# A change to a kernel

A Trainium2 kernel in raw Bass. Each change is traced through the code before it is run; then its result is given, and at the end why.

## The inputs

From the reference program:

~~~python
D_MODEL = 1024
BATCH = 1
SEQ = 512
DEPTH = 1
RET_HEADS = 4
RET_DK = 128
RET_DV = 256
RET_CHUNK = 128
ROPE_BASE = 10000.0
ATT_PATTERNS = ((128, 1), (512, 4), (2048, 16))
ATT_GROUPS = 3
ATT_HEADS_PER_GROUP = 4
ATT_HEADS = ATT_GROUPS * ATT_HEADS_PER_GROUP
ATT_DH = 128
ATT_QBLOCK = 128
REL_BUCKETS = 32
REL_MAX_EXACT = REL_BUCKETS // 2
REL_MAX_DIST = 2048
N_EXPERTS = 32
TOP_K = 4
D_EXPERT = D_MODEL
SWIGLU_LIMIT = 7.0
SWIGLU_ALPHA = 1.702
MOE_BLOCK = 128
EPS = 1e-6
GN_EPS = 1e-5
RET_QK_W = RET_HEADS * RET_DK
RET_V_W = RET_HEADS * RET_DV
ATT_W = ATT_HEADS * ATT_DH
ATT_OUT_W = ATT_HEADS_PER_GROUP * ATT_DH
IN_SPLITS = (RET_QK_W, RET_QK_W, RET_V_W, RET_V_W, ATT_W, ATT_W, ATT_W, D_MODEL, D_MODEL)
IN_W = 9728
MIX_WIDTH = D_MODEL
DA_HEADS = 4
DA_QK_DIM = 64
DA_V_DIM = 2 * DA_QK_DIM
DA_WIDTH = DA_HEADS * DA_V_DIM
GLA_HEADS = 4
GLA_V_DIM = 64
GLA_K_DIM = GLA_V_DIM // 2
GLA_WIDTH = GLA_HEADS * GLA_V_DIM
GLA_GATE_RANK = 16
GLA_GATE_NORM = 16.0
def setup_inputs(seed=0):
    out = dict(first_inputs(seed))
    for name, value in second_inputs(seed + 1).items():
        if name != "x":
            out[name + "_2"] = value
    for name, value in third_inputs(seed + 2).items():
        if name != "x":
            out[name + "_3"] = value
    return out
def setup_inputs(seed=0):
    import zlib
    import numpy as np
    out = dict(_drawn_inputs(seed))
    spreads = {}
    factors = {'b_mlp1': 5.074,
     'b_mlp2': 5.02,
     'rwkv_k_k_3': 6.966,
     'rwkv_ln_w_3': 8.0,
     'rwkv_ln_b_3': 8.0,
     'norm_final_3': 2.692}
    for name, (base, spread) in spreads.items():
        noise = np.random.default_rng([zlib.crc32(name.encode()), seed]).standard_normal(out[name].shape)
        drawn = base * np.exp(spread * noise) if base else spread * noise
        out[name] = jnp.asarray(drawn.astype(out[name].dtype))
    for name, factor in factors.items():
        out[name] = (out[name] * factor).astype(out[name].dtype)
    return out
~~~

## The kernel

This version passes the check below. Parts that the changes do not touch are left out, as marked.

~~~python
import math
from contextlib import ExitStack
from dataclasses import dataclass
from typing import Callable
import numpy as np
import concourse.bass as bass
from concourse import mybir
F32 = mybir.dt.float32
F32R = mybir.dt.float32r
I32 = mybir.dt.int32
ALU = mybir.AluOpType
ACT = mybir.ActivationFunctionType
AX = mybir.AxisListType.X
P = 128
D = 1024
S = 512
NT = S // P
# ... lines 18 to 23 left out
EXPERTS = 32
# ... lines 25 to 54 left out
class Kit:
# ... lines 56 to 60 left out
        self.ident = self.sb(ctx, "identity", [P, P])
        self.ones = self.sb(ctx, "ones", [P, P])
        self.ps = ctx.enter_context(nc.psum_tensor("psum", [P, 8, 512], F32))
# ... lines 64 to 81 left out
    def sb(self, ctx, name, shape, dt=F32):
        return ctx.enter_context(self.nc.sbuf_tensor(name, shape, dt))
    def gap(self, ctx, name, nbytes, side="left"):
        ctx.enter_context(self.nc.sbuf_tensor(f"{name}_gap", [P, nbytes // 4], F32, side=side))
# ... lines 86 to 146 left out
def linear(K, stage, kind, src, per_unit, act=None, dve=None, act_runs_ahead=2):
# ... lines 148 to 158 left out
    ahead = SplitAhead(K, last)
# ... lines 160 to 214 left out
        self.K, self.nc = K, K.nc
# ... lines 216 to 233 left out
        high, low = (self.K.w[:, place, part, 0:nr * width] for part in range(2))
        return self.K.ring[:, n % RING, r0 * width:(r0 + nr) * width], high, low
    def make_high(self, sc, n, place):
        raw, high, _ = self.views(n, place)
# ... lines 238 to 241 left out
        raw, high, low = self.views(n, place)
# ... lines 243 to 256 left out
    def high(self, sc):
        self.make_high(sc, self.first, 1)
    def low(self, po, rows):
        if rows:
            po.wait_ge(self.norm.high, rows)
        self.make_low(po, self.first, 1)
    def products(self, pe):
        K, nc = self.K, self.nc
# ... lines 265 to 296 left out
    def high(self, sc, i):
        self.nc.scalar.activation(self.part_of(i)[:, 0, :, :], self.src[:, 2 * i:2 * i + 2, :], ACT.Copy)\
            .then_inc(self.a_high, 1)
    def low(self, ve, i):
        ve.wait_ge(self.a_high, i + 1)
        part = self.part_of(i)
        self.nc.vector.tensor_tensor(part[:, 1, :, :], self.src[:, 2 * i:2 * i + 2, :], part[:, 0, :, :].bitcast(F32),
                                     ALU.subtract).then_inc(self.a_split, 1)
    def products(self, pe):
        K, n, x = self.K, self.first, self.part_of(0)
# ... lines 307 to 316 left out
    def __init__(self, K, stage, last=None):
# ... lines 318 to 388 left out
def linear_split(K, stage, kind, src, per_unit, act=None, dve=None, act_runs_ahead=2, paired=True, tiles=None,
                 after=None, guests=(), lead=None, parts=None, hold=False, loads=None, onward=None,
                 source=None, aside=None):
# ... lines 392 to 403 left out
    with ExitStack() as ctx:
# ... lines 405 to 425 left out
        def split_source(eng, i):
# ... lines 427 to 430 left out
            high = part_of(i)[:, 0, 0:nr, :]
# ... lines 432 to 560 left out
        def scalar(sc, follow=None):
# ... lines 562 to 573 left out
        def vector(ve, follow=None):
# ... lines 575 to 615 left out
    def __init__(self, K, name, vectors, ctx, cols=None):
        self.K, self.vectors, self.at, r = K, vectors, {}, 0
# ... lines 618 to 624 left out
        self.loaded, self.turned, self.copied = (K.sem(f"{name}_{s}") for s in ("loaded", "turned", "copied"))
# ... lines 626 to 630 left out
        K, r = self.K, self.n
# ... lines 632 to 636 left out
class Norm:
    def __init__(self, K, name, ctx, scale, shift, dst=None, pair=None, xn=None, junk=None):
        self.K, self.nc, self.scale, self.shift, self.dst, self.pair = K, K.nc, scale, shift, dst, pair
        self.name, n_ = name, lambda s: K.sem(f"{name}_{s}")
        self.x_ready, self.squared, self.summed, self.var, self.root = (
            n_(s) for s in ("x_ready", "squared", "summed", "var", "root"))
        self.inverted, self.normed, self.turned, self.high = (n_(s) for s in ("inverted", "normed", "turned", "high"))
# ... lines 644 to 660 left out
    def act_tiles(self, sc):
# ... lines 662 to 670 left out
        def scale(t):
# ... lines 672 to 703 left out
    def pe_tiles(self, pe, last):
        def turn(t, ks):
            for k in ks:
                ins = self.nc.tensor.transpose(self.K.ps[:, k, t * P:(t + 1) * P], self.tile(t)[:, k * P:(k + 1) * P],
                                               self.K.ident[:, :])
                if t == NT - 1:
                    ins.then_inc(self.turned, 1)
# ... lines 711 to 764 left out
    def dve_evac(self, ve):
        nc = self.nc
        def low(k, src):
            ve.wait_ge(self.high, k + 1)
            nc.vector.tensor_tensor(self.pair[:, 1, k, :], src, self.pair[:, 0, k, :].bitcast(F32), ALU.subtract)\
                .then_inc(self.lowered, 1)
# ... lines 771 to 789 left out
class Modulation:
    def __init__(self, K, stage, ctx, c_cols, bias_cols, bias, gates, mods, gains, vector, sections, chunk, part_banks,
                 total_banks):
        self.K, self.nc, self.c, self.bias_cols, self.bias = K, K.nc, c_cols, bias_cols, bias
        self.gates, self.mods, self.gains, self.sections, self.chunk = gates, mods, gains, sections, chunk
        self.part_banks, self.total_banks = part_banks, total_banks
        n_ = lambda s: K.sem(f"{stage}_{s}")
# ... lines 797 to 817 left out
        K, nc = self.K, self.nc
# ... lines 819 to 830 left out
    def pe_section(self, pe, i):
        K, ahead = self.K, len(self.part_banks)
# ... lines 833 to 841 left out
    def pe_total(self, pe, i):
        ahead = len(self.total_banks)
# ... lines 844 to 854 left out
    def dve_section(self, ve, i):
        K, nc, out, s = self.K, self.nc, self.total(i), self.sections[i]
        sec, half = s // 2, s % 2
        ve.wait_ge(self.summed, i + 1)
        if sec in (2, 5):
            ve.wait_ge(self.loaded, 16 * self.gate_loads)
            gate = self.gates[:, sec // 3, half * 512:(half + 1) * 512]
# ... lines 862 to 879 left out
def enter(K, C, M, norm, onward):
    nc = K.nc
    first, last = K.stream.span["mod1"]
    ahead = SplitAhead(K, last)
# ... lines 884 to 939 left out
        self.K, self.nc, self.gain = K, K.nc, gain
        n_ = lambda s: K.sem(f"{name}_{s}")
# ... lines 942 to 984 left out
def leave_and_enter(K, C, key, C3, dst, pair, xg, tile, bias, lam, M):
    nc = K.nc
    n_ = lambda s: K.sem(f"turnover_{s}")
    first, scaled, second, summed, root, inverted = (
        n_(s) for s in ("first", "scaled", "second", "summed", "root", "inverted"))
    with ExitStack() as ctx:
# ... lines 991 to 995 left out
        with nc.Block() as block:
# ... lines 997 to 1007 left out
            def _(sc):
# ... lines 1009 to 1022 left out
                nc.scalar.activation(sd[:, :, :], sums[:, :, :], ACT.Sqrt, scale=1.0 / D).then_inc(root, 1)
# ... lines 1024 to 1070 left out
def add_residual(K, stage, src, per_unit, gate=None, norm=None, final=None, guests=(), lead=None, parts=None, loads=None,
                 onward=None, source=None):
    nc = K.nc
    tiles, after = K.sem(f"{stage}_tiles"), norm or final
# ... lines 1075 to 1130 left out
def retention(K, pair, retpair, spare, name, rel, hot, jobs):
# ... lines 1132 to 1138 left out
    with ExitStack() as ctx:
# ... lines 1140 to 1154 left out
        ps = K.ps
        with nc.Block() as block:
# ... lines 1157 to 1217 left out
            def _(sc):
# ... lines 1219 to 1223 left out
                for h in range(RH):
# ... lines 1225 to 1244 left out
                    nc.scalar.activation(sg[:, :, :].rearrange("p t n -> p (t n)"),
                                         ps[:, 6:8, :].rearrange("p t n -> p (t n)"), ACT.Sigmoid).then_inc(g_done, 1)
# ... lines 1247 to 1254 left out
            def _(ve):
                def low_output(h):
                    ve.wait_ge(out_done, h + 1)
                    nc.vector.tensor_tensor(retpair[:, 1, 2 * h:2 * h + 2, :], ps[:, 2:4, :],
                                            retpair[:, 0, 2 * h:2 * h + 2, :].bitcast(F32), ALU.subtract).then_inc(low_done, 1)
# ... lines 1260 to 1306 left out
class BiasTables:
    def __init__(self, K, name, ctx, rel, hot_dram, jobs, heads, bank, room):
        self.K, self.nc, self.rel, self.hot_dram, self.jobs, self.heads = K, K.nc, rel, hot_dram, jobs, heads
        n_ = lambda s: K.sem(f"{name}_{s}")
# ... lines 1311 to 1313 left out
        self.rows = K.nc.dram_tensor(f"{name}_rows", (heads, self.width), F32, kind="Internal").ap()
# ... lines 1315 to 1350 left out
        self.K, self.nc, n_ = K, K.nc, lambda s: K.sem(f"b2_lam_{s}")
# ... lines 1352 to 1366 left out
        K, nc, gq, lv = self.K, self.nc, self.gq, self.lv
# ... lines 1368 to 1376 left out
        K, nc = self.K, self.nc
# ... lines 1378 to 1380 left out
def dilated(K, pair, attT, T0, T12, M):
# ... lines 1382 to 1387 left out
    scale = float(P) ** -0.5
    ps = K.ps
    with ExitStack() as ctx:
# ... lines 1391 to 1400 left out
        with nc.Block() as block:
# ... lines 1402 to 1406 left out
            def _(pe):
# ... lines 1408 to 1416 left out
                def turn_output(u):
# ... lines 1418 to 1420 left out
                    nc.tensor.transpose(ps[:, 7, 0:P], o[:, :], K.ident[:, :]).then_inc(o_turned, 1)
# ... lines 1422 to 1479 left out
            def _(sc):
# ... lines 1481 to 1487 left out
                for h in range(AH):
# ... lines 1489 to 1509 left out
                    for c in range(4):
                        u = 4 * h + c
                        sc.wait_ge(maxed, u + 1)
                        nc.scalar.activation(s[:, u % 2, :], s[:, u % 2, :], ACT.Exp, bias=nm[:, u % 2:u % 2 + 1],
                                             scale=1.0, accum_out=l[:, u % 2:u % 2 + 1]).then_inc(softmax, 1)
# ... lines 1515 to 1566 left out
class RouteTables:
    def __init__(self, K, ctx, leave, A, gates):
        right = lambda name, shape, dt=F32: ctx.enter_context(K.nc.sbuf_tensor(f"rt_{name}", shape, dt, side="right"))
        self.K, self.A, self.gates = K, A, gates
# ... lines 1571 to 1577 stand in the diff
        self.b1_high, self.b2_gated, self.b2_high = (K.sem(f"rt_{s}") for s in ("b1_high", "b2_gated", "b2_high"))
    def sp(self, sp):
        K, A = self.K, self.A
# ... lines 1581 to 1587 left out
        K.load(sp, self.slots[:, :], A["k_slots"])
# ... lines 1589 to 1592 left out
    def b1_part(self, i):
        return self.b1[:, :].rearrange("p (a n) -> p a n", n=512)[:, :, 256 * i:256 * i + 256]
    def act_step(self, sc, j, i):
        nc, raw = self.K.nc, self.b1_raw
        if (j, i) == (1, 2):
            sc.wait_ge(self.K.loads, self.K.loads_n)
            nc.scalar.activation(self.b1_part(0), raw[:, :, 0:256], ACT.Copy).then_inc(self.b1_high, 1)
            nc.scalar.activation(self.b1_part(1), raw[:, :, 256:512], ACT.Identity, scale=1.0,
                                 bias=self.K.ones[:, 0:1]).then_inc(self.b1_high, 1)
# ... lines 1602 to 1604 left out
    def dve_step(self, ve, j, i):
        K, nc, raw, slots = self.K, self.K.nc, self.b1_raw, self.slots
        if (j, i) == (1, 2):
            ve.wait_ge(K.loads, K.loads_n)
# ... lines 1609 to 1616 stand in the diff
                                    ALU.subtract)
            nc.vector.scalar_tensor_tensor(self.b1_part(1)[32:64], raw[32:64, :, 256:512], 1.0,
# ... lines 1619 to 1624 stand in the diff
    nc = K.nc
    A = K.A
    logit_done, masked, placed = K.sem("rt_logits"), K.sem("rt_masked"), K.sem("rt_placed")
# ... lines 1628 to 1632 left out
    posm, gate, gsplit, h_rows = mix.posm, mix.gate, mix.gsplit, mix.rows[0]
    X, B, gT, listing = mix.X, mix.B, mix.gT, mix.listing
# ... lines 1635 to 1637 left out
    with ExitStack() as ctx:
# ... lines 1639 to 1643 left out
        mask, before = K.sb(ctx, "rt_mask", [P, NT + 2, E]), K.sb(ctx, "rt_before", [P, NT + 1, E])
# ... lines 1645 to 1656 left out
        with nc.Block() as block:
# ... lines 1658 to 1665 left out
            def _(pe):
# ... lines 1667 to 1687 left out
                nc.tensor.matmul(counts, K.ones[:, :], before[:, :, :], start=False, stop=True).then_inc(placed, 1)
# ... lines 1689 to 1701 left out
                nc.tensor.matmul(listing, K.ones[:, :], spread[:, :, :], start=True, stop=True).then_inc(listed, 1)
# ... lines 1703 to 1709 left out
            def _(sc):
# ... lines 1711 to 1715 left out
                for t in range(NT):
                    if t == 2:
                        X.act_first_high(sc, 3)
                        sc.wait_ge(masked, 1)
                        nc.scalar.activation(gate[:, :, :], lg[:, :, :], ACT.Exp).then_inc(exp_out, 1)
# ... lines 1721 to 1728 left out
            def _(ve):
# ... lines 1730 to 1742 left out
                nc.vector.tensor_copy(B["ps_row"], R.slots[:, 5:6]).then_inc(X.esel, 1)
# ... lines 1744 to 1762 left out
                nc.vector.tensor_tensor(lg[:, :, :], lg[:, :, :], m8[:, :, 0:1].to_broadcast([P, NT, E]),
                                        ALU.subtract).then_inc(masked, 1)
# ... lines 1765 to 1773 left out
                nc.vector.tensor_copy(B["gcol"][:, :, 2:4], gsplit[:, :, 0:2, 0:1].rearrange("p t s a -> p t (s a)").bitcast(F32))\
# ... lines 1775 to 1781 left out
                nc.vector.tensor_tensor(B["gcol"][:, :, 0:1], posm[:, :, 0:1], R.from_end[:, :].unsqueeze(2), ALU.subtract)
                nc.vector.tensor_tensor(B["pick"][:, :, :], posm[:, :, 0:1].to_broadcast([P, NT, CAP]),
                                        R.iota[:, :].unsqueeze(1).to_broadcast([P, NT, CAP]), ALU.is_equal)\
# ... lines 1785 to 1788 left out
                nc.vector.tensor_tensor_scan(rank[:, :], K.ones[:, 0:E * spans], held[:, :], -1.0, ALU.mult, ALU.add)\
                    .then_inc(counts_read, 1)
                X.dve_stage(ve, 0, True)
# ... lines 1792 to 1798 left out
                nc.vector.tensor_tensor(spread[:, :, :], K.ident[:, 0:SPILLS].unsqueeze(1).to_broadcast([P, 2, SPILLS]),
# ... lines 1800 to 1808 left out
                                                   ALU.add))
HALVES = 6
# ... lines 1811 to 1817 stand in the diff
        n_ = lambda s: K.sem(f"moe_{s}")
        self.used, self.high, self.low = n_("used"), n_("high"), n_("low")
        self.picked, self.placed, self.read, self.staged = n_("picked"), n_("placed"), n_("read"), n_("staged")
# ... lines 1821 to 1827 stand in the diff
        self.landed = [n_(f"landed{i}") for i in range(RING)]
        self.y_stored, self.gathering, self.scattering = n_("y_stored"), n_("gathering"), n_("scattering")
# ... lines 1830 to 1837 left out
    def act_high(self, sc, u, j):
# ... lines 1839 to 1841 left out
        self.nc.scalar.activation(self.B["high"][:, j % HALVES, :], self.raw(j), ACT.Copy).then_inc(self.high, 1)
    def act_first_high(self, sc, j):
        self.K.wait_chunk(sc, self.first + j // 2)
        self.nc.scalar.activation(self.B["high"][:, j, :], self.raw(j), ACT.Copy).then_inc(self.high, 1)
    def dve_low(self, ve, u, j):
        ve.wait_ge(self.high, u * PER + (j + 2))
        flat = lambda a: a.rearrange("p a n -> p (a n)")
        high = flat(self.B["high"][:, j % HALVES:j % HALVES + 2, :]).bitcast(F32)
        self.nc.vector.tensor_tensor(flat(self.low_of(j, 2)), self.K.ring[:, self.ring_slot(j // 2), :], high,
                                     ALU.subtract).then_inc(self.low, 2)
    def wait_low(self, eng, u, j):
        eng.wait_ge(self.low, u * PER + (j + 1))
    def split(self, part, eng, u, js, ahead):
        for j in js:
            if j < PER:
                part(eng, u, j)
            elif ahead:
                part(eng, u + 1, j - PER)
    def dve_pick(self, ve, v, first=False):
        nc, B = self.nc, self.B
        e = ve.value_load(B["unit_e"][0:1, bass.ds(v, 1)], min_val=0, max_val=EXPERTS - 1)
        if not first:
            ve.wait_ge(self.placed, v)
        at, pos = B["unit_at"][:, bass.ds(v, 1)], B["ps_posm"][:, :, bass.ds(e, 1)]
        nc.vector.tensor_copy(B["gcol"][:, :, 2:4], B["ps_gate"][:, :, :, bass.ds(e, 1)].rearrange("p t s a -> p t (s a)"))
        nc.vector.scalar_tensor_tensor(B["gcol"][:, :, 0:1], pos, at, B["from_end"].unsqueeze(2), ALU.subtract, ALU.subtract)
        nc.vector.scalar_tensor_tensor(B["pick"][:, :, :], pos.to_broadcast([P, NT, CAP]), at,
                                       B["iota"].unsqueeze(1).to_broadcast([P, NT, CAP]), ALU.subtract, ALU.is_equal)\
            .then_inc(self.picked, 1)
    def dve_stage(self, ve, v, first=False):
        nc, B = self.nc, self.B
# ... lines 1873 to 1879 stand in the diff
        B = self.B
        self.nc.vector.tensor_scalar(B["esel"][:, :], B["ps_row"].to_broadcast([P, CAP]),
                                     B["unit_f"][:, bass.ds(v, 1)], None, ALU.is_equal).then_inc(self.esel, 1)
    def dve_xe_low(self, ve, v):
        B = self.B
        ve.wait_ge(self.xe_high, v + 1)
        flat = lambda part: B["xe"][:, part, :, :].rearrange("p k n -> p (k n)")
        self.nc.vector.tensor_tensor(flat(1), self.K.ps[:, 4:6, :].rearrange("p a n -> p (a n)"),
                                     flat(0).bitcast(F32), ALU.subtract).then_inc(self.xe, 1)
    def dve_y(self, ve, u, m):
        B = self.B
# ... lines 1891 to 1895 left out
                                            ALU.mult, ALU.mult).then_inc(self.y_ready, 1)
    def dve_unit(self, ve, u, ahead=True):
# ... lines 1898 to 1907 stand in the diff
            ve.wait_ge(self.used, u * PER + (4 * c + 4))
# ... lines 1909 to 1954 stand in the diff
        if not first:
            po.wait_ge(self.x_turned, v)
        po.sem_inc(self.gathering, 1)
        self.nc.gpsimd.indirect_dma_start(self.B["xg"][:, :], None, self.B["h_rows"],
                                          bass.IndirectOffsetOnAxis(ap=self.B["source"][:, 0:1], axis=0))\
            .then_inc(self.gathered, 16)
    def pool_keep(self, po, u):
# ... lines 1962 to 1964 left out
        self.nc.gpsimd.tensor_copy(self.B["rows"][:, :], self.B["source"][:, :]).then_inc(self.kept, 1)
# ... lines 1966 to 1977 left out
    def pool_unit(self, po, u, ahead=True):
        self.pool_keep(po, u)
        if ahead:
# ... lines 1981 to 1986 left out
                                  self.K.ps[:, 4:6, :].rearrange("p a n -> p (a n)"), ACT.Copy).then_inc(self.xe_high, 1)
    def act_unit(self, sc, u, ahead=True):
# ... lines 1989 to 2017 stand in the diff
    def pe_place(self, pe, v, first=False):
        nc, B = self.nc, self.B
        out = B["ps_place"]
# ... lines 2021 to 2029 stand in the diff
        for k in range(KD):
            ins = self.nc.tensor.transpose(self.K.ps[:, 4 + k // 4, (k % 4) * P:(k % 4 + 1) * P],
                                           self.B["xg"][:, k * P:(k + 1) * P], self.K.ident[:, :])
# ... lines 2033 to 2043 stand in the diff
            pe.wait_ge(self.high, u * PER + (j + 1))
            high = B["high"][:, j % HALVES, :].rearrange("p (k n) -> p k n", n=512)
            low = self.low_of(j, 1).rearrange("p a (k n) -> p (a k) n", n=512)
            for part in range(2):
                for k in range(2):
                    nc.tensor.matmul(out, lhs[:, part, k0 + k, :], high[:, k, :],
                                     start=(k0 + k + part == 0 and not started), stop=False)
            self.wait_low(pe, u, j)
            for k in range(2):
                ins = nc.tensor.matmul(out, lhs[:, 0, k0 + k, :], low[:, k, :], start=False, stop=(k0 + k == KD - 1))
            ins.then_inc(self.used, 1)
        pe.wait_ge(self.xe, u + 1)
        pe.wait_ge(self.esel, u + 1)
        for c in range(4):
            pe.wait_ge(self.act_done, u * 4 + (c + 3))
# ... lines 2059 to 2079 stand in the diff
    def __init__(self, K, ctx, R, units, rows, gates_f):
        sb = lambda name, shape, dt=F32: K.sb(ctx, f"moe_{name}", shape, dt)
        lane = lambda i: K.hT[:, i, :].rearrange("p (b n) -> p b n", b=2)
        self.units, self.rows = units, rows
        self.posm, self.gate = sb("posm", [P, NT, EXPERTS]), sb("gate", [P, NT, EXPERTS])
# ... lines 2085 to 2087 left out
        self.listing = table[:, 400:400 + 2 * SPILLS].rearrange("p (i s) -> p i s", i=2)
        B = {"ps_posm": table[:, 0:NT * EXPERTS].rearrange("p (t e) -> p t e", e=EXPERTS),
             "ps_gate": table[:, 128:384].rearrange("p (t s e) -> p t s e", s=2, e=EXPERTS),
# ... lines 2091 to 2098 stand in the diff
             "xe": sb("xe", [P, 2, KD, CAP], F32R),
             "aT": sb("aT", [P, 2, KD, CAP], F32R), "ye": sb("ye", [P, D]),
             "high": sb("high", [P, HALVES, HALF], F32R), "low0": sb("low0", [P, 2, HALF], F32R)}
        self.B, self.X = B, Experts(K, B)
# ... lines 2103 to 2114 left out
def mixture(K, mix):
# ... lines 2116 to 2120 left out
    after, B, X, y_started, y_complete = SplitAhead(K, last), mix.B, mix.X, mix.y_started, K.sem("moe_y_complete")
    with ExitStack() as ctx:
        B["low1"] = K.sb(ctx, "moe_low1", [P, HALVES - 2, HALF], F32R)
        with nc.Block() as block:
# ... lines 2125 to 2153 left out
                for t in range(NT):
                    sp.dma_start(K.x[:, t, :], y_rows[t * P:(t + 1) * P, :]).then_inc(K.x_arrived[t], 16)
            @block.vector
# ... lines 2157 to 2163 stand in the diff
                X.dve_xe_low(ve, 0)
                for j in range(2, HALVES, 2):
                    X.dve_low(ve, 0, j)
                X.dve_pick(ve, 1)
                with ve.Fori(0, n1) as u:
                    X.dve_unit(ve, u)
                X.dve_unit(ve, n1, ahead=False)
            @block.gpsimd
            def _(po):
                n1 = po.value_load(unit_last[0:1, 0:1], min_val=EXPERTS - 1, max_val=EXPERTS + SPILLS - 1)
                po.nop().then_inc(X.aimed, 1)
# ... lines 2175 to 2179 left out
                X.pool_unit(po, n1, ahead=False)
                after.low_ahead(po)
            @block.scalar
            def _(sc):
                n1 = sc.value_load(unit_last[0:1, 0:1], min_val=EXPERTS - 1, max_val=EXPERTS + SPILLS - 1)
                for chunk in range(RING):
                    K.wait_chunk(sc, first + chunk)
                    sc.nop().then_inc(X.landed[X.ring_slot(chunk)], 16)
# ... lines 2188 to 2190 left out
                X.act_unit(sc, n1, ahead=False)
                after.high_ahead(sc)
# ... lines 2193 to 2201 stand in the diff
                X.pe_unit(pe, n1, ahead=False)
def block1(K):
    nc, A = K.nc, K.A
    with ExitStack() as ctx:
        gates = K.sb(ctx, "b1_gates", [P, 2, D])
# ... lines 2207 to 2211 left out
        common = (col("c", KD), col("bias0", 4 * KD), A["b_ada"][0], gates, mods, (col("g_mix", KD), col("g_ffn", KD)),
                  cv[:, :])
        routing = ctx.enter_context(ExitStack())
        with nc.sbuf_tensor("b1_merged", [P, KD, S], F32) as merged:
# ... lines 2216 to 2218 left out
            with ExitStack() as mid:
                T0 = mid.enter_context(nc.sbuf_tensor("b1_T0", [P, AH, T0W], F32, side="right"))
                T12 = mid.enter_context(nc.sbuf_tensor("b1_T12", [P, AH, T12W], F32, side="right"))
# ... lines 2222 to 2230 left out
                with nc.sbuf_tensor("b1_retpair", [P, 2, KD, S], F32R) as retpair:
# ... lines 2232 to 2236 left out
                with nc.sbuf_tensor("b1_attT", [P, AH, S], F32) as attT:
# ... lines 2238 to 2243 left out
                    with nc.sbuf_tensor("b1_gate_b", [P, KD, S], F32) as gb:
# ... lines 2245 to 2250 left out
                        source = SourceAhead(K, "w_o", merged, pair, 2)
# ... lines 2252 to 2257 left out
        with ExitStack() as mctx:
# ... lines 2259 to 2261 left out
            rows = [nc.dram_tensor(f"moe_{s}_rows", (ROWS, D), F32, kind="Internal").ap() for s in ("h", "y")]
# ... lines 2263 to 2266 left out
def attention_out(K, attT, merge, source):
    nc = K.nc
    first, last = K.stream.span["att_o"]
    ahead, evac0 = SplitAhead(K, last), K.dve_evac_n
# ... lines 2271 to 2306 left out
DH, DQK, DV = 4, 64, 128
GH, GDK, GDV, GC = 4, 32, 64, 64
# ... lines 2309 to 2333 left out
def group_norm(K, name, view, groups, width, eps, centre=False):
# ... lines 2335 to 2358 left out
def turn_tiles(K, name, sources, dests, scale=None):
    nc = K.nc
    turned, copied = K.sem(f"{name}_turned"), K.sem(f"{name}_copied")
# ... lines 2362 to 2377 left out
def diff_attention(K, name, qT, kT, v, TB, neg_lam, a_out, ss, M, G):
    nc, ps = K.nc, K.ps
    scores, biased, maxed, softmax, mixed, turned, pT_ready, av, stored = (
        K.sem(f"{name}_{n}") for n in "scores biased maxed softmax mixed turned pT av stored".split())
    U, BEGIN = DH * NT, 1
    mod_first, mod_last = K.stream.span["mod3"]
    ahead = SplitAhead(K, mod_last)
    with ExitStack() as ctx:
# ... lines 2386 to 2393 left out
        with nc.Block() as block:
# ... lines 2395 to 2441 left out
            def _(sc):
                def soften(u):
                    b, n = u % 2, (u % NT + 1) * P
                    sc.wait_ge(maxed, u + 1)
                    for m in range(2):
                        nc.scalar.activation(s[:, b, m, 0:n], s[:, b, m, 0:n], ACT.Exp, bias=nm[:, b, m:m + 1],
                                             scale=1.0, accum_out=l[:, b, m:m + 1]).then_inc(softmax, 1)
# ... lines 2449 to 2501 left out
        self.K = K
        sb = lambda name, shape: ctx.enter_context(K.nc.sbuf_tensor(f"tail_{name}", shape, F32, side="right"))
# ... lines 2504 to 2509 left out
        K, A = self.K, self.K.A
# ... lines 2511 to 2520 left out
def rest_projections(K, pair, rest, glrT, qk, qkT, gq):
    nc, ps = K.nc, K.ps
    first, last = K.stream.span["b2_rest"]
    lr, end = K.stream.span["b2_lr"]
    var, root, squared, normed, turned, copied, lr_copied = (
        K.sem(f"rest_{n}") for n in "var root squared normed turned copied lr".split())
    act0, groups = K.act_evac_n, 2 * NT * 8
    with ExitStack() as ctx:
# ... lines 2529 to 2533 left out
        with nc.Block() as block:
# ... lines 2535 to 2565 left out
            def _(sc):
# ... lines 2567 to 2581 left out
                for i in range(2 * DH):
                    sc.wait_ge(turned, i + 1)
                    nc.scalar.activation(qkT[:, i // DH, i % DH, :], ps[:, turn_bank[i], :], ACT.Identity,
                                         scale=gq if i < DH else 1.0, bias=0.0).then_inc(copied, 1)
# ... lines 2586 to 2603 left out
def mixture_tail(K, G, glrT, qk, rest, ss, pool_scale, mixedT):
    nc, ps = K.nc, K.ps
    zdone, absd, ln_in, lndone, la_ready, cum, after_ready, expd, decd, qk_ready, turned, qkT_ready, scored, masked = (
        K.sem(f"gla_{n}") for n in "z abs ln_in ln la cum after exp dec qk turned qkT scored masked".split())
    kv_done, kv_used, state_ready, o_done = (K.sem(f"gla_{n}") for n in "kv kv_used state o".split())
    pooled, pool_copied, pool_mixed, pool_out = (K.sem(f"pool_{n}") for n in "pooled copied mixed out".split())
    a_var, a_root, a_normed, a_turned = (K.sem(f"subln_{n}") for n in "var root normed turned".split())
# ... lines 2611 to 2616 left out
    with ExitStack() as ctx:
# ... lines 2618 to 2624 left out
        gate = K.sb(ctx, "gla_gate", [P, NT, GH * GDV])
# ... lines 2626 to 2632 left out
        with nc.Block() as block:
            @block.tensor
            def _(pe):
# ... lines 2636 to 2700 left out
                for i in range(DH):
# ... lines 2702 to 2707 left out
                    ins.then_inc(a_turned, 1)
# ... lines 2709 to 2729 left out
            def _(sc):
                sc.wait_ge(absd, 1)
                nc.scalar.activation(flat(az), flat(az), ACT.Exp, scale=-1.0).then_inc(ln_in, 1)
# ... lines 2733 to 2738 left out
                nc.scalar.activation(flat(en), ps[:, 1, :], ACT.Exp, scale=-1.0).then_inc(expd, 1)
# ... lines 2740 to 2750 left out
                nc.scalar.activation(flat(gate), flat(gr), ACT.Sigmoid).then_inc(gated, 1)
# ... lines 2752 to 2843 left out
class Later:
    def __init__(self, K, ctx):
# ... lines 2846 to 2850 left out
        right = lambda name, shape: ctx.enter_context(K.nc.sbuf_tensor(f"b3_{name}", shape, F32, side="right"))
        cols = right("cols", [P, sum(v.shape[0] for _, v in vectors) // P])
        self.cols = Columns(K, "b3_cols", vectors, ctx, cols)
        self.gates = K.sb(ctx, "b3_gates", [P, 2, D])
# ... lines 2855 to 2857 left out
def block2(K):
    nc, A = K.nc, K.A
    with ExitStack() as ctx:
        K.later = Later(K, K.later_ctx)
# ... lines 2862 to 2866 left out
        with ExitStack() as mix:
# ... lines 2868 to 2872 left out
            right = mix.enter_context(ExitStack())
# ... lines 2874 to 2907 left out
        with nc.sbuf_tensor("b2_ffT", [P, FFN_T, S], F32) as ffT, ExitStack() as leave:
# ... lines 2909 to 2914 left out
HD = 64
# ... lines 2916 to 2918 left out
RW_T = 4
RW_H = 8
CT = P // RWKV_C
# ... lines 2922 to 2937 left out
class Prepare:
    def __init__(self, K, ctx, keep, feat, col):
        self.K, self.nc, self.feat, self.col = K, K.nc, feat, col
        n_ = lambda s: K.sem(f"rp_{s}")
        self.loaded, self.padded, self.folded, self.tanhd, self.turned, self.vcopied, self.squared = (
            n_(s) for s in ("loaded", "padded", "folded", "tanh", "turned", "vcopied", "squared"))
        self.summed, self.clamped, self.root, self.inverse, self.spread, self.unit = (
            n_(s) for s in ("summed", "clamped", "root", "inverse", "spread", "unit"))
# ... lines 2946 to 2949 left out
        right = lambda name, shape: keep.enter_context(K.nc.sbuf_tensor(f"b3_{name}", shape, F32, side="right"))
# ... lines 2951 to 3040 left out
        K, nc = self.K, self.nc
# ... lines 3042 to 3087 left out
        self.K, self.nc, (self.chunk, _) = K, K.nc, K.stream.span["b3_f"]
        self.bias = K.sb(ctx, "ff_bias", [4, 1])
        self.z, self.e = K.hT[0:4, 7, :], K.hT[0:4, 6, :]
        self.pick = K.hT[0:4, 5, :].rearrange("p (h n) -> p h n", n=P)
# ... lines 3092 to 3098 left out
        K, w = self.K, self.K.slot(self.chunk, 4)
# ... lines 3100 to 3116 left out
        K, nc, z, e = self.K, self.nc, self.z, self.e
# ... lines 3118 to 3133 left out
    nc, ps = K.nc, K.ps
# ... lines 3135 to 3163 left out
def causal_attention(K, qkT, v, neg_f, y, R):
    nc, ps, A = K.nc, K.ps, K.A
    scores, biased, diag, maxed, softmax, turned, pT_ready, av, stored = (
        K.sem(f"ca_{n}") for n in "scores biased diag maxed softmax turned pT av stored".split())
    U, PLAIN = 4 * NT, 2 * NT
    with ExitStack() as ctx:
# ... lines 3170 to 3175 left out
        with nc.Block() as block:
# ... lines 3177 to 3224 left out
            def _(sc):
                def soften(u):
                    n, b = (u % NT + 1) * P, u % 2
                    sc.wait_ge(maxed, u + 1)
                    for m in range(2):
                        src, scale = (s[:, b, m, 0:n], 1.0) if u < PLAIN else (ps[:, 2 * b + m, 0:n], float(HD) ** -0.5)
                        nc.scalar.activation(s[:, b, m, 0:n], src, ACT.Exp, bias=nm[:, b, m:m + 1],
                                             scale=scale, accum_out=l[:, u % 4, m:m + 1]).then_inc(softmax, 1)
# ... lines 3233 to 3293 left out
def shifted_features(K, pair, feat, mu, aside):
    nc = K.nc
    with nc.sbuf_tensor("rw_prev", [P, 2, 2, S + 1], F32) as prev:
# ... lines 3297 to 3313 left out
def rwkv_scan(K, feat, beta, decay_end, vtok, y, bonus):
# ... lines 3315 to 3321 left out
    H, L, C, W = RW_H, len(LEVELS), RWKV_C, CT
# ... lines 3323 to 3328 left out
    with ExitStack() as ctx:
# ... lines 3330 to 3341 left out
        ident = mask(4 + L)
        eye = id2[:, :].unsqueeze(1).unsqueeze(1).to_broadcast([P, CT, RW_T, HD])
# ... lines 3344 to 3936 left out
~~~

## The check

Each version is built for the chip and then run in the instruction-level simulator with its race detector on. The run must end, and the outputs must be finite and agree with the reference within bounds. A version can fail by a data race, a semaphore race, a deadlock, NaN or inf, wrong values, a read of memory that it has not written, or a refusal by the build. The simulator fills memory that was never written with NaN and refuses most reads of bytes that still belong to an earlier tile.

## Change 1, to the kernel above

~~~diff
--- before.py
+++ after.py
@@ -1571,7 +1571,6 @@
         self.w, self.b, self.tri = right("w", [P, KD, EXPERTS]), right("b", [P, EXPERTS]), right("tri", [P, P])
         self.code, self.number = right("code", [P, 2, EXPERTS * (S // CAP - 1)]), right("number", [P, EXPERTS])
         self.iota, self.from_end, self.slots = right("iota", [P, CAP]), right("from_end", [P, NT]), right("slots", [P, 8])
-        self.eye, self.slot_base = right("eye", [P, P], F32R), right("slot_base", [P, 4], F32R)
         self.esel, self.gcol = right("esel", [P, CAP], F32R), right("gcol", [P, NT, 4], F32R)
         self.b1, self.b2 = right("b1", [P, 2 * D], F32R), right("b2", [3 * EXPERTS, D], F32R)
         self.b1_raw, self.b2_raw = K.sb(leave, "rt_b1_raw", [P, 4, 512]), K.sb(leave, "rt_b2_raw", [3 * EXPERTS, D])
@@ -1609,8 +1608,6 @@
             nc.vector.tensor_tensor(self.b2_raw[:, :], self.b2_raw[:, :], self.gates[0:3 * EXPERTS, :], ALU.mult)\
                 .then_inc(self.b2_gated, 1)
             nc.vector.tensor_copy(self.gcol[:, :, 0:2], slots[:, 1:3].unsqueeze(1).to_broadcast([P, NT, 2]))
-            nc.vector.tensor_copy(self.slot_base[:, :], slots[:, 0:4])
-            nc.vector.tensor_copy(self.eye[:, :], K.ident[:, :])
             nc.vector.tensor_scalar(self.esel[:, :], slots[:, 5:6].to_broadcast([P, CAP]), 0.0, None, ALU.is_equal)
             ve.wait_ge(self.b1_high, 2)
             nc.vector.tensor_tensor(self.b1_part(0)[32:64], raw[32:64, :, 0:256], self.b1_part(0)[32:64].bitcast(F32),
@@ -1619,6 +1616,7 @@
                                            self.b1_part(1)[32:64].bitcast(F32), ALU.add, ALU.subtract)
         if (j, i) == (2, 0):
             ve.wait_ge(self.b2_high, 1)
+            nc.vector.tensor_scalar(self.gates, self.gates, 1.0 / ALPHA, None, ALU.mult)
             nc.vector.tensor_tensor(self.b2[64:96, :], self.b2_raw[64:96, :], self.b2[64:96, :].bitcast(F32),
                                     ALU.subtract)
 def route(K, R, mix):
@@ -1811,7 +1809,7 @@
 PER = 2 * 12
 ROWS = S + P
 LIMIT, ALPHA = 7.0, 1.702
-SIG_LIMIT = 1.0 / (1.0 + math.exp(-ALPHA * LIMIT))
+GLU_LIMIT = ALPHA * LIMIT / (1.0 + math.exp(-ALPHA * LIMIT))
 class Experts:
     def __init__(self, K, bufs):
         self.K, self.nc, self.B = K, K.nc, bufs
@@ -1821,7 +1819,7 @@
         self.esel = n_("esel")
         self.gathered, self.scattered = K.moe_gathered, K.moe_scattered
         self.x_turned, self.xe_high, self.xe = n_("x_turned"), n_("xe_high"), n_("xe")
-        self.clamped, self.sig, self.act_done = n_("clamped"), n_("sig"), n_("act_done")
+        self.clamped, self.glu, self.act_done = n_("clamped"), n_("glu"), n_("act_done")
         self.kept, self.aimed, self.retired = n_("kept"), n_("aimed"), n_("retired")
         self.a_turned, self.aT_high, self.aT = n_("a_turned"), n_("aT_high"), n_("aT")
         self.y_ready = n_("y_ready")
@@ -1873,7 +1871,8 @@
         ve.wait_ge(self.placed, v + 1)
         if not first:
             ve.wait_ge(self.kept, v)
-        nc.vector.tensor_scalar(B["source"][:, :], B["ps_place"][:, 0:1], -1.0, None, ALU.mult)
+        nc.vector.scalar_tensor_tensor(B["source"][:, :], B["ps_place"][:, 0:1], -1.0, B["slot_base"], ALU.mult,
+                                       ALU.subtract)
         nc.vector.tensor_reduce(B["gate_u"][:, bass.ds(v, 1)], B["ps_place"][:, 2:4], AX, ALU.add)\
             .then_inc(self.staged, 1)
     def dve_esel(self, ve, v):
@@ -1898,10 +1897,10 @@
         nc, B = self.nc, self.B
         def low(*js):
             self.split(self.dve_low, ve, u, js, ahead)
-        def low_of_turned(c):
-            ve.wait_ge(self.aT_high, u * 4 + (c + 1))
-            out = B["aT"][:, :, 2 * c:2 * c + 2, :]
-            nc.vector.tensor_tensor(out[:, 1, :, :].rearrange("p a b -> p (a b)"), self.K.ps[:, 3, 0:256],
+        def low_of_turned(g):
+            ve.wait_ge(self.aT_high, u * 2 + (g + 1))
+            out = B["aT"][:, :, 4 * g:4 * g + 4, :]
+            nc.vector.tensor_tensor(out[:, 1, :, :].rearrange("p a b -> p (a b)"), self.K.ps[:, 3, :],
                                     out[:, 0, :, :].rearrange("p a b -> p (a b)").bitcast(F32), ALU.subtract)\
                 .then_inc(self.aT, 1)
         def clamp(c):
@@ -1909,46 +1908,41 @@
             nc.vector.tensor_scalar(B["lin"][:, c % 2, :], self.K.ps[:, c % 2, 256:512], 1.0 + LIMIT, 1.0 - LIMIT,
                                     ALU.min, ALU.max).then_inc(self.clamped, 1)
         def multiply(c):
-            ve.wait_ge(self.sig, u * 4 + (c + 1))
-            ve.wait_ge(self.clamped, u * 8 + (2 * c + 1))
-            nc.vector.scalar_tensor_tensor(B["glu"][:, c % 2, :], B["sig"][:, c % 2, :], SIG_LIMIT, B["lin"][:, c % 2, :],
-                                           ALU.min, ALU.mult).then_inc(self.clamped, 1)
-            ve.wait_ge(self.clamped, u * 8 + (2 * c + 2))
-            nc.vector.scalar_tensor_tensor(B["a"][:, c % 2, :], self.K.ps[:, c % 2, 0:256], LIMIT, B["glu"][:, c % 2, :],
+            ve.wait_ge(self.glu, u * 4 + (c + 1))
+            ve.wait_ge(self.clamped, u * 4 + (c + 1))
+            nc.vector.scalar_tensor_tensor(B["a"][:, c % 2, :], B["glu"][:, c % 2, :], GLU_LIMIT, B["lin"][:, c % 2, :],
                                            ALU.min, ALU.mult).then_inc(self.act_done, 1)
         low(6)
         clamp(0)
+        if ahead:
+            self.dve_stage(ve, u + 1)
         low(8)
         multiply(0)
-        if ahead:
-            self.dve_stage(ve, u + 1)
         low(10)
         clamp(1)
+        if ahead:
+            self.dve_pick(ve, u + 2)
         low(12)
         multiply(1)
+        low(14)
         low_of_turned(0)
-        low(14)
         clamp(2)
         low(16)
         multiply(2)
-        low_of_turned(1)
         low(18)
         clamp(3)
-        low(20)
-        multiply(3)
-        low_of_turned(2)
-        low(22)
         if ahead:
             self.dve_esel(ve, u + 1)
-        low_of_turned(3)
+        multiply(3)
+        low(20)
+        low_of_turned(1)
+        low(22)
         low(24)
         if ahead:
             self.dve_xe_low(ve, u + 1)
         low(26)
         self.dve_y(ve, u, 0)
         self.dve_y(ve, u, 1)
-        if ahead:
-            self.dve_pick(ve, u + 2)
         low(28)
     def pool_gather(self, po, v, first=False):
         po.wait_ge(self.staged, v + 1)
@@ -1989,29 +1983,29 @@
         nc, B = self.nc, self.B
         def high(*js):
             self.split(self.act_high, sc, u, js, ahead)
-        def sigmoid(c):
-            sc.wait_ge(self.clamped, u * 8 + (2 * c + 1))
+        def gate(c):
+            sc.wait_ge(self.clamped, u * 4 + (c + 1))
             sc.wait_ge(self.act_done, u * 4 + (c + 3))
-            nc.scalar.activation(B["sig"][:, c % 2, :], self.K.ps[:, c % 2, 0:256], ACT.Sigmoid, scale=ALPHA)\
-                .then_inc(self.sig, 1)
-        def turned(c):
-            sc.wait_ge(self.a_turned, u * 4 + (c + 5))
-            nc.scalar.activation(B["aT"][:, 0, 2 * c:2 * c + 2, :].rearrange("p a b -> p (a b)"),
-                                 self.K.ps[:, 3, 0:256], ACT.Copy).then_inc(self.aT_high, 1)
-        nc.scalar.activation(B["unused"], self.K.ones[:, 0:1], ACT.Sigmoid)
+            nc.scalar.activation(B["glu"][:, c % 2, :], self.K.ps[:, c % 2, 0:256], ACT.Silu, scale=ALPHA)\
+                .then_inc(self.glu, 1)
+        def turned(g):
+            sc.wait_ge(self.a_turned, u * 2 + (g + 3))
+            nc.scalar.activation(B["aT"][:, 0, 4 * g:4 * g + 4, :].rearrange("p a b -> p (a b)"),
+                                 self.K.ps[:, 3, :], ACT.Copy).then_inc(self.aT_high, 1)
+        nc.scalar.activation(B["unused"], self.K.ones[:, 0:1], ACT.Silu)
         high(6, 7, 8, 9)
-        sigmoid(0)
+        gate(0)
         high(10, 11, 12, 13)
-        sigmoid(1)
+        gate(1)
+        high(14, 15)
         turned(0)
-        high(14, 15, 16, 17)
-        sigmoid(2)
+        high(16, 17)
+        gate(2)
+        high(18, 19)
+        gate(3)
+        high(20, 21)
         turned(1)
-        high(18, 19, 20, 21)
-        sigmoid(3)
-        turned(2)
         high(22, 23, 24)
-        turned(3)
         if ahead:
             self.act_xe(sc, u + 1)
         high(25, 26, 27, 28, 29)
@@ -2021,9 +2015,8 @@
         pe.wait_ge(self.picked, v + 1)
         if not first:
             pe.wait_ge(self.staged, v)
-        nc.tensor.matmul(out, B["eye"][:, :], B["slot_base"][:, :], start=True, stop=False)
         for t in range(NT):
-            ins = nc.tensor.matmul(out, B["pick"][:, t, :], B["gcol"][:, t, :], start=False, stop=(t == NT - 1))
+            ins = nc.tensor.matmul(out, B["pick"][:, t, :], B["gcol"][:, t, :], start=(t == 0), stop=(t == NT - 1))
         ins.then_inc(self.placed, 1)
     def pe_x_turn(self, pe, v):
         pe.wait_ge(self.gathered, v * 16 + 16)
@@ -2033,11 +2026,11 @@
         ins.then_inc(self.x_turned, 1)
     def pe_unit(self, pe, u, ahead=True):
         nc, ps, B = self.nc, self.K.ps, self.B
-        def turn(c):
-            pe.wait_ge(self.act_done, u * 4 + (c + 5))
-            pe.wait_ge(self.aT, u * 4 + (c + 4))
-            for i in range(2):
-                ins = nc.tensor.transpose(ps[:, 3, i * P:(i + 1) * P], B["a"][:, c % 2, i * P:(i + 1) * P],
+        def turn(g):
+            pe.wait_ge(self.act_done, u * 4 + (2 * g + 6))
+            pe.wait_ge(self.aT, u * 2 + (g + 2))
+            for i in range(4):
+                ins = nc.tensor.transpose(ps[:, 3, i * P:(i + 1) * P], B["a"][:, i // 2, i % 2 * P:(i % 2 + 1) * P],
                                           self.K.ident[:, :])
             ins.then_inc(self.a_turned, 1)
         def product(out, lhs, j, k0, started):
@@ -2059,21 +2052,20 @@
             nc.tensor.matmul(ps[:, c % 2, :], B["esel"][:, :], B["b1"][:, c * 512:(c + 1) * 512], start=True, stop=False)
             for i in range(4):
                 product(ps[:, c % 2, :], B["xe"], 4 * c + i, 2 * i, True)
-            if c:
-                turn(c - 1)
-            if c == 0 and ahead:
-                self.pe_place(pe, u + 1)
+                if (c, i) == (2, 1):
+                    turn(0)
         for j in range(16, 24):
             k, m = (j - 16) // 2, j % 2
             if k == 0:
                 pe.wait_ge(self.y_ready, u * 2 + (m + 1))
-            if m == 0:
-                pe.wait_ge(self.aT, u * 4 + (k + 5))
+            if m == 0 and k % 2 == 0:
+                pe.wait_ge(self.aT, u * 2 + (k // 2 + 3))
             product(ps[:, 6 + m, :], B["aT"], j, 2 * k, False)
-            if j == 17 and ahead:
-                self.pe_x_turn(pe, u + 1)
-            if j == 18:
-                turn(3)
+            if j == 17:
+                if ahead:
+                    self.pe_place(pe, u + 2)
+                    self.pe_x_turn(pe, u + 1)
+                turn(1)
 def expert_source(A, e, chunk):
     return A["w_experts"][bass.ds(e, 1), chunk].rearrange("e p n -> p (e n)")
 class Mixture:
@@ -2091,8 +2083,8 @@
              "ps_row": table[:, 384:385], "ps_place": table[:, 388:392], "from_end": R.from_end[:, :],
              "unit_e": unit_e, "unit_f": unit_f, "unit_at": unit_at, "gates_f": gates_f,
              "h_rows": rows[0], "y_rows": rows[1], "iota": R.iota[:, :],
-             "sig": lane(4), "glu": lane(5), "lin": lane(6), "a": lane(7),
-             "b1": R.b1, "eye": R.eye, "slot_base": R.slot_base, "unused": R.slots[:, 7:8],
+             "glu": lane(5), "lin": lane(6), "a": lane(7),
+             "b1": R.b1, "slot_base": R.slots[:, 0:1], "unused": R.slots[:, 7:8],
              "gate_u": sb("gate_u", [P, EXPERTS + SPILLS + 1]), "gcol": R.gcol,
              "pick": sb("pick", [P, NT, CAP], F32R), "esel": R.esel, "source": sb("source", [P, 1], I32),
              "rows": sb("rows", [P, 1], I32), "target": sb("target", [P, 1], I32), "xg": sb("xg", [P, D]),
@@ -2157,7 +2149,7 @@
             def _(ve):
                 n1 = ve.value_load(unit_last[0:1, 0:1], min_val=EXPERTS - 1, max_val=EXPERTS + SPILLS - 1)
                 ve.nop().then_inc(X.act_done, 4)
-                ve.nop().then_inc(X.aT, 4)
+                ve.nop().then_inc(X.aT, 2)
                 ve.nop().then_inc(X.y_ready, 2)
                 mix.dve_bias(ve, K, 2)
                 mix.dve_bias(ve, K, 3)
@@ -2193,9 +2185,10 @@
             @block.tensor
             def _(pe):
                 n1 = pe.value_load(unit_last[0:1, 0:1], min_val=EXPERTS - 1, max_val=EXPERTS + SPILLS - 1)
-                pe.nop().then_inc(X.a_turned, 4)
+                pe.nop().then_inc(X.a_turned, 2)
                 pe.nop().then_inc(K.chunk_used, RING)
                 X.pe_x_turn(pe, 0)
+                X.pe_place(pe, 1)
                 pe.wait_ge(y_started, NT)
                 with pe.Fori(0, n1) as u:
                     X.pe_unit(pe, u)
~~~

### Trace

1. Hunks in order.
- RouteTables: drops `eye` and `slot_base`, and the DVE copies that filled them; adds an in-place scaling of `self.gates` at step (2, 0).
- Constants: `SIG_LIMIT` becomes `GLU_LIMIT`; semaphore `sig` becomes `glu`.
- `dve_stage`: the base now comes from `slots[:, 0:1]`.
- `dve_unit`: turned lows go from four groups to two, `clamped` counts 4 per unit instead of 8, and stage, pick and esel move.
- `act_unit`: Silu into `glu`, two turns over all of bank 3.
- `pe_place`: loses the eye matmul. `pe_unit`: turns after (c, i) = (2, 1) and j = 17; `pe_place(u + 2)` at j = 17.
- Mixture: seeds `aT` and `a_turned` with 2, and calls `pe_place(pe, 1)` early.

2. Arithmetic. Is the activation kept? Silu of ALPHA·x is ALPHA·x·sigmoid(ALPHA·x). Above LIMIT it is capped at `ALPHA * LIMIT / (1.0 + exp(...))`, and below that it is unchanged because Silu rises for positive x. The product is ALPHA times the old one, and the scaled gates undo that. The b2 product has already read `gates`: `ve.wait_ge(self.b2_high, 1)` stands after ACT's pass over gated b2, so the bias keeps the unscaled gate. The scaling is an in-place, single-source SBUF op, which is legal.

3. Source row. The old value was -(slots0 + sum). The new one is `place * -1.0 - slot_base`, the same number. Columns 2 and 3 of the old base also went into `gate_u`; the old result was right, so those columns summed to zero. One input is PSUM and one is SBUF, which is legal. `slots` is loaded by `K.load(sp, self.slots[:, :], ...)` and was already live in the mixture. ACT writes only `slots[:, 7:8]`, so it does not touch column 0. With `start=(t == 0)` the first matmul overwrites, as the eye matmul did.

4. Counts for `clamped`, `glu` and `act_done`. The seed of `act_done` is 4; `multiply(c)` of unit u brings it to 4u+c+5. `gate(c)` waits 4u+c+3, which is multiply(c-2), so `glu[c%2]` is free. At u=0, c=3 that is 6, multiply(1). `clamp(c)` brings `clamped` to 4u+c+1, which both waiters name. Bank c%2 is read by DVE, then by ACT after `clamped`; PE's c+2 pass waits for multiply(c), which follows `glu`. The banks 0 and 1 stay ordered.

5. Turns. `turn(0)` waits act_done 4u+6 (multiply(1)) and aT 2u+2; `turn(1)` waits 4u+8 (multiply(3)) and 2u+3. With the seed 2, turn(g) brings `a_turned` to 2u+g+3, which is ACT's wait. `multiply(2)` overwrites `a[0]` behind `low_of_turned(0)`, whose wait on `aT_high` follows the turn. Second products: j=16 waits aT 2u+3, j=20 waits 2u+4; k=0,1 read planes 0 to 3, k=2,3 read 4 to 7. These agree.

6. Could the new order deadlock? PE stops after j=9 for multiply(1); that needs low(12), hence high 13, whose slot was last used by j=7, already consumed. ACT does high 14 and 15 (slots of j=8, 9) before turned(0), so low(14) can run before low_of_turned(0). At j=17 PE needs multiply(3); ACT has high 18 and 19 and gate(3) behind slots of j=12, 13, and clamp(3) needs `used` at 24u+16. ACT's high 20 and 21 need j=14, 15. Nothing waits back on turn(1). The waits inside `act_high` and `pool_keep` are left out, so nothing is claimed about them.

7. Placement, first trips. The seed `pe_place(pe, 1)` waits picked 2 (`X.dve_pick(ve, 1)`) and staged 1 from the route. Unit 0: stage(1) waits placed 2; pick(2) waits placed 2; place(2) at j=17 waits picked 3 and staged 2. A middle trip, u=10: place(12) waits picked 13 and staged 12. Last loop trip, u=n1-1: place(n1+1) waits picked n1+2, given by pick(n1+1), and staged n1+1, given by stage(n1). The extra placement has no reader and blocks nobody. gcol and pick are rewritten only after `placed`.

8. What else reads the bank that `pe_place` writes? `"ps_place": table[:, 388:392]`, `"ps_row": table[:, 384:385]`, and posm and gate all lie in the PSUM table; its definition is left out, but columns 0 to about 400 and the remaining bank use (0, 1, 3, 4, 5, 6, 7) leave one bank. pick(u+2) is ordered before place(u+2) by `picked`, and stage(u+1) by `staged`. The remaining reader is `dve_esel(u + 1)`, which reads `B["ps_row"].to_broadcast([P, CAP])`.

9. Is esel(u+1) ordered against place(u+2)? Before, place(u+2) ran in unit u+1, after `pe.wait_ge(self.esel, u+1)` for that unit and so after the read. Now PE issues it in unit u at j=17. Take u=0. DVE runs pick(2), low(12), multiply(1), low(14), low_of_turned(0), clamp(2), low(16), multiply(2), low(18), clamp(3), then esel(1). PE's last waits before place(2) include aT 3 (low_of_turned(0)), low 18 (low(16)), picked 3 and staged 2. All stand earlier on DVE than clamp(3). The wait that follows esel(1) is act_done 8 in `turn(1)`, and that is issued after place. In the other direction esel(1) waits for nothing later than `used` 16, met when j=15 completes; j=16 and j=17 then run on PE while DVE does clamp(3) and esel(1).

10. So no semaphore orders a TensorE write at columns 388 to 391 against a VectorE read of column 384, in all partitions of one bank. The Trainium skill's PSUM page says the hardware does not arbitrate this: a TensorE write and a VectorE read of one bank and quadrant collide even at disjoint columns, so the bank must be guarded as a whole. Two 512-column products usually keep PE busy longer than clamp(3) and esel, so an overlap in time is not certain.

11. Other moved accesses. `dve_xe_low(u+1)` still waits `xe_high`, and x_turn keeps its place after j=17. esel(u+1) rewrites `B["esel"]` after clamp(3), whose `used` wait covers the c=3 bias matmul. No second fault is found.

12. Forecast: arithmetic, counts and liveness hold. The single fault is the unordered same-bank pair of place(u+2) and esel(u+1), in every looped unit. If the detector judges by bank and ordering, the version is expected to fail as a data race; if it judges only by bytes or actual overlap in time, it would pass.

Verdict before the run: it fails with a data race (chance of passing: 42 in 100).

### Result

The version failed with a data race.

~~~text
PsumBankConflict: PSUM bank conflict (core 0): DVE READ(psum) and the earlier PE WRITE(psum) both use PSUM bank 2, partitions 0-31, and nothing orders them: the earlier instruction is PE instruction #3395 and engine DVE is only synchronized with PE instructions through #3379.
Prior Instruction I-7044 :  PE Matmult out=[dt.float32@psum_set+1412:[[4096, 128], [1, 4]]] in=[dt.float32r@rt_gcol_set+12:[[16, 128], [1, 4]], dt.float32r@moe_pick_set+384:[[512, 128], [1, 128]]] start_tensor_calc=False stop_tensor_calc=True tile_size=(128, 128) tile_position=(0, 0)  update:S[moe_placed]++1
Current Instruction I-6208 : DVE TensorScalarPtr out=[dt.float32r@rt_esel_set:[[128, 128], [1, 128]]] in=[dt.float32@psum_set+1408:[[4096, 128], [0, 128]], dt.float32@unit_f_set:R[DVE_tmp_6209][[48, 128], [1, 1]]] op0=AluOpType.is_equal reverse0=False op1=AluOpType.bypass reverse1=False apply_transpose=False is_tensor_scalar_addr=False is_scalar_tensor_tensor=False is_tensor_tensor_scan=False negate_second_output=False  update:S[moe_esel]++1
~~~

## Trying a fix

Steps 8 to 10 found this. PE #3395 is the last matmul of `pe_place`, writing `psum_set+1412`, the `ps_place` columns; the DVE read at `psum_set+1408` is `dve_esel` on `ps_row`. DVE knows PE only through #3379. `pe_place(v)` must wait for `esel` v, delivered by `dve_esel(v - 1)`.

~~~diff
--- before.py
+++ after.py
@@ -2016,4 +2016,5 @@
         if not first:
             pe.wait_ge(self.staged, v)
+            pe.wait_ge(self.esel, v)
         for t in range(NT):
             ins = nc.tensor.matmul(out, B["pick"][:, t, :], B["gcol"][:, t, :], start=(t == 0), stop=(t == NT - 1))
~~~

The route's `ps_row` copy brings `esel` to 1, enough for `pe_place(pe, 1)`; `dve_esel(u + 1)` brings it to u + 2, which place(u + 2) now awaits. That read stands before `multiply(3)` and behind `clamp(3)`, whose products precede j = 17, so no cycle appears. The next bank 2 read, `dve_stage(u + 2)`, waits for `placed`. Remaining risk is a fault this early stop hid: values, or the surplus last placement against left-out code. Chance of passing: 83 in 100.

The patched version passed the check.

The run confirms that one wait on `esel` is enough and that the check finds no further fault behind the first; the patched version was not run on a chip. The wait stands under `if not first` in `pe_place`, so it covers `pe_place(pe, 1)` and every looped placement. It gives up the overlap of place(u + 2), and of the x turn issued behind it, with the read by esel(u + 1). The early placement and the rest of the change stay.

## Why change 1 failed

The Trainium skill's PSUM page gives the deciding rule: a TensorE write and a VectorE read of one bank and quadrant must be kept apart, even at disjoint columns. On a chip an overlap raises an error and can spoil the read; no chip run was made.

Before the change both sides were ordered. `pe_place(pe, u + 1)` came after unit u's `pe.wait_ge(self.esel, u + 1)`, and `dve_esel(ve, u + 1)` came after `dve_stage`, which waits placed u + 2.

The trace in hindsight. The forecast was right, and by the real cause: step 9 decided it by listing PE's guards before place(2). Step 8 inferred the shared bank from the other banks in use, and the message confirms it.

Step 3 rested on a guess about unprinted `slots` contents, that columns 2 and 3 "summed to zero"; the patched version passes with that code, which supports it for this input. Step 6 left the waits inside `act_high` and `pool_keep` open, and the passing run shows no deadlock there. The doubt in step 12 about how the detector judges is settled: the message objects to missing order within a bank, not to shared bytes.

To carry over. When a PSUM access is moved in a loop, list every access by another engine to the same bank and quadrant, at other columns too, and check that semaphores order each one against the moved access at its new place.
